# A change to a kernel

A Trainium2 kernel in Tile. Each change is traced through the code before it is run; then its result is given, and at the end why.

## The inputs

From the reference program:

~~~python
D_MODEL = 1024
BATCH = 1
SEQ = 1024
DEPTH = 1
GRID_W = 64
CTX_LEN = 256
N_FOURIER_GROUPS = 4
FOURIER_GROUP_W = 128
FOURIER_W = N_FOURIER_GROUPS * FOURIER_GROUP_W
N_HEADS = 8
QK_NOPE = 64
QK_ROPE = 32
HEAD_QK = QK_NOPE + QK_ROPE
V_DIM = 64
Q_LORA = 256
KV_LORA = 128
MLA_W = N_HEADS * V_DIM
N_BRANCH = 2
D_FF = 4 * D_MODEL
D_IN = FOURIER_W + Q_LORA + KV_LORA + QK_ROPE + N_BRANCH * D_MODEL
ROPE_THETA = 10000.0
Q_BLOCK = 128
EPS = 1e-6
kernel_name = "hybrid_fourier_mla_dit_block"
_drawn_inputs = setup_inputs
def setup_inputs(seed: int = 0) -> dict:
    key = jax.random.key(seed)
    ks = jax.random.split(key, 24)
    D, L = D_MODEL, DEPTH
    def w(k, shape, fan_in, mult=1.0):
        return jax.random.normal(k, shape, jnp.float32) * (mult * fan_in ** -0.5)
    def gain(k, shape):
        return 1.0 + 0.05 * jax.random.normal(k, shape, jnp.float32)
    return {
        "x": jax.random.normal(ks[0], (BATCH, SEQ, D), jnp.float32),
        "c": jax.random.normal(ks[1], (BATCH, D), jnp.float32),
        "ctx": jax.random.normal(ks[2], (BATCH, CTX_LEN, D), jnp.float32),
        "c_ctx": jax.random.normal(ks[3], (D,), jnp.float32),
        "ada_w": w(ks[4], (L, D, 6 * D), D, 0.5),
        "ada_b": 0.02 * jax.random.normal(ks[5], (L, 6 * D), jnp.float32),
        "norm1_g": gain(ks[6], (L, D)),
        "norm2_g": gain(ks[7], (L, D)),
        "w_in": w(ks[8], (L, D, D_IN), D),
        "b_gate": 0.02 * jax.random.normal(ks[9], (L, N_BRANCH * D), jnp.float32),
        "w_fourier": w(ks[10], (L, FOURIER_W, D), FOURIER_W),
        "q_norm_g": gain(ks[11], (L, Q_LORA)),
        "w_qb": w(ks[12], (L, Q_LORA, N_HEADS * HEAD_QK), Q_LORA),
        "kv_norm_g": gain(ks[13], (L, KV_LORA)),
        "w_kvb": w(ks[14], (L, KV_LORA, N_HEADS * (QK_NOPE + V_DIM)), KV_LORA),
        "q_gain": gain(ks[15], (L, HEAD_QK)),
        "k_gain": gain(ks[16], (L, HEAD_QK)),
        "w_mla_o": w(ks[17], (L, MLA_W, D), MLA_W),
        "w_out": w(ks[18], (L, D, D), D),
        "w_up": w(ks[19], (L, D, D_FF), D),
        "w_down": w(ks[20], (L, D_FF, D), D_FF),
    }
def setup_inputs(seed=0):
    import zlib
    import numpy as np
    out = dict(_drawn_inputs(seed))
    spreads = {}
    factors = {'ctx': 8.0,
     'c_ctx': 6.662,
     'norm1_g': 7.972,
     'b_gate': 23.109,
     'q_norm_g': 8.0,
     'w_qb': 3.945,
     'kv_norm_g': 8.0,
     'q_gain': 8.0,
     'k_gain': 8.0,
     'norm2_g': 4.965}
    for name, (base, spread) in spreads.items():
        noise = np.random.default_rng([zlib.crc32(name.encode()), seed]).standard_normal(out[name].shape)
        drawn = base * np.exp(spread * noise) if base else spread * noise
        out[name] = __import__('jax').numpy.asarray(drawn.astype(out[name].dtype))
    for name, factor in factors.items():
        out[name] = (out[name] * factor).astype(out[name].dtype)
    return out
~~~

## The kernel

This version passes the check below. Parts that the changes do not touch are left out, as marked.

~~~python
import math
from contextlib import ExitStack, nullcontext
import concourse.bass as bass
import concourse.tile as tile
from concourse import mybir
from concourse._compat import with_exitstack
from concourse.masks import make_identity
F32 = mybir.dt.float32
F32R = mybir.dt.float32r
F16 = mybir.dt.float16
BF16 = mybir.dt.bfloat16
I32 = mybir.dt.int32
AF = mybir.ActivationFunctionType
ALU = mybir.AluOpType
AX = mybir.AxisListType
P = 128
T = 1024
HF = 512
NC_ = 256
KB = 8
NH = 8
EPS = 1e-6
ADAB, N1G, N2G, BG, QNG, KVNG, QG, KG, KN = 0, 48, 56, 64, 80, 82, 83, 84, 85
LN_PS = 14.0 * math.log(2.0)
@with_exitstack
def hybrid_layer_kernel(ctx, tc, xT, ctxT, cvec, cctx, adaw, smalls, w_in, w_qb, w_kvk, w_kvv, w_fo, w_f64,
                        w_mo, w_out, w_up, w_dn, tab, cch, sch, cpos, spos, alt, out):
    nc = tc.nc
    cst = ctx.enter_context(tc.tile_pool(name="cst", bufs=1))
    heap = ctx.enter_context(tc.tile_pool(name="heap", bufs=1))
    ps = ctx.enter_context(tc.tile_pool(name="ps", bufs=1, space=bass.MemoryType.PSUM))
    dp = ctx.enter_context(tc.tile_pool(name="dp", bufs=1, space=bass.MemoryType.DRAM))
    cnt = [0]
    def nm(s):
        cnt[0] += 1
        return f"{s}{cnt[0]}"
    def U(shape=(P, HF), dt=F32):
        return heap.tile(list(shape), dt, name=nm("u"), tag="u", bufs=58)
    def Tm(shape=(P, HF), dt=F32):
        return heap.tile(list(shape), dt, name=nm("t"), tag="t", bufs=8)
    def AB(shape, dt=F32):
        return heap.tile(list(shape), dt, name=nm("ab"), tag="ab", bufs=5)
    PB = {"p0": 2, "p1": 2, "p2": 2, "p4": 2}
    CYC = ["p0", "p1", "p2", "p4"]
    cyc = [0]
    def PS(tag=None, shape=(P, HF)):
        if tag is None:
            tag = CYC[cyc[0] % 4]
            cyc[0] += 1
        return ps.tile(list(shape), F32, name=nm("ps"), tag=tag, bufs=PB[tag])
    def D(shape, dt=F32):
        return dp.tile(list(shape), dt, name=nm("d"))
    def f32(ap):
        return ap.bitcast(F32)
    def mm(o, l, r, start, stop):
        return nc.tensor.matmul(o, lhsT=l, rhs=r, start=start, stop=stop)
    def mm3(o, trip, start=True, stop=True):
        n = len(trip)
        m0 = None
        for i, (lh, ll, rh, rl) in enumerate(trip):
            m = mm(o, lh, rh, start and i == 0, False)
            m0 = m0 or m
            mm(o, lh, rl, False, False)
            mm(o, ll, rh, False, stop and i == n - 1)
        return m0.ins
    def tt(o, a, b, op, eng=None):
        (eng or nc.vector).tensor_tensor(out=o, in0=a, in1=b, op=op)
    def stt(o, a, s, b, op0, op1):
        nc.vector.scalar_tensor_tensor(out=o, in0=a, scalar=s, in1=b, op0=op0, op1=op1)
    def act(o, i, f, **k):
        nc.scalar.activation(out=o, in_=i, func=f, **k)
    def split(src, h, l, eng=None):
        act(h, src, AF.Copy)
        tt(l, src, f32(h), ALU.subtract, eng)
    def wsplit(src, rows=P, cols=T, eng=None):
        raw = heap.tile([rows, cols], F32, name=nm("wr"), tag="wr", bufs=2)
        nc.sync.dma_start(out=raw, in_=src)
        h = heap.tile([rows, cols], F32R, name=nm("wh"), tag="wh", bufs=3)
        l = heap.tile([rows, cols], F32R, name=nm("wl"), tag="wl", bufs=3)
        split(raw, h, l, eng)
        return h, l
    def rchain(pin, inv, rows, n, mk):
        v = mk((rows, n))
        nc.vector.tensor_scalar(out=v, in0=pin, scalar1=inv, scalar2=EPS, op0=ALU.mult, op1=ALU.add)
        y = mk((rows, n))
        act(y, v, AF.Abs_reciprocal_sqrt)
        s = mk((rows, n))
        act(s, y, AF.Square)
        stt(v, v, -0.5, s, ALU.mult, ALU.mult)
        stt(s, v, 1.5, y, ALU.add, ALU.mult)
        return s
    sm = cst.tile([P, 86], F32, name="sm")
    nc.sync.dma_start(out=sm, in_=smalls)
    ones = cst.tile([P, P], F32, name="ones")
    nc.vector.memset(ones, 1.0)
    onesr = cst.tile([P, P], F32R, name="onesr")
    act(onesr, ones, AF.Copy)
    ident = cst.tile([P, P], F32, name="ident")
    make_identity(nc, ident)
    adam = cst.tile([P, 48], F32, name="adam")
    adac = cst.tile([P, 16], F32, name="adac")
    ax = cst.tile([P, 8], F32, name="ax")
    ac = cst.tile([P, 8], F32, name="ac")
    ax2 = cst.tile([P, 8], F32, name="ax2")
    g1h = cst.tile([P, 8], F32, name="g1h")
    bg2 = cst.tile([P, 16], F32, name="bg2")
    nc.vector.tensor_scalar_mul(out=bg2, in0=sm[:, BG:BG + 16], scalar1=0.5)
    qgs = cst.tile([P, 1], F32, name="qgs")
    nc.vector.tensor_scalar_mul(out=qgs, in0=sm[:, QG:QG + 1], scalar1=96.0 ** -0.5)
    lnps = cst.tile([P, 1], F32, name="lnps")
    nc.vector.memset(lnps, LN_PS)
    selq = cst.tile([P, 15], F32, name="selq")
    nc.vector.memset(selq, 0.0)
    nc.vector.memset(selq[:, 7:8], 1.0)
    selk = cst.tile([P, 14], F32, name="selk")
    nc.vector.memset(selk, 0.0)
    nc.vector.memset(selk[0:64, 6:7], 1.0)
    nc.vector.memset(selk[64:128, 7:8], 1.0)
    def silu_of(src):
        s = heap.tile([P, T], F32, name=nm("sil"), tag="sil", bufs=1)
        nc.sync.dma_start(out=s, in_=src.broadcast_to([P, T]))
        act(s, s, AF.Silu)
        return s
    def ada(sil, blk, col, mk="wr"):
        bias = sm[:, ADAB + blk:ADAB + blk + 1]
        if mk == "u":
            for i in range(2):
                raw = U()
                nc.sync.dma_start(out=raw, in_=adaw[blk][:, i * HF:(i + 1) * HF])
                junk = Tm((P, HF), BF16)
                nc.vector.tensor_tensor_reduce(out=junk, in0=raw, in1=sil[:, i * HF:(i + 1) * HF], scale=1.0,
                                               scalar=col if i else bias, op0=ALU.mult, op1=ALU.add, accum_out=col)
            return
        raw = AB((P, T)) if mk == "ab" else heap.tile([P, T], F32, name=nm("wr"), tag="wr", bufs=2)
        nc.sync.dma_start(out=raw, in_=adaw[blk])
        junk = Tm((P, T), BF16)
        nc.vector.tensor_tensor_reduce(out=junk, in0=raw, in1=sil, scale=1.0, scalar=bias,
                                       op0=ALU.mult, op1=ALU.add, accum_out=col)
    def stats_mm(o, sqs):
        for i, s in enumerate(sqs):
            mm(o, ones, s, i == 0, i == len(sqs) - 1)
    def modul(xk, a, R, b, h, l, n=HF, pool=False):
        t = Tm((P, n))
        stt(t, xk, a, R, ALU.mult, ALU.mult)
        if pool:
            act(t, t, AF.Identity, bias=b)
            split(t, h, l, nc.gpsimd)
            return
        act(h, t, AF.Identity, bias=b)
        stt(l, t, b, f32(h), ALU.add, ALU.subtract)
    gate_d = [[D([P, HF]) for _ in range(2)] for _ in range(16)]
    wq_d = [[D([96, HF]) for _ in range(2)] for _ in range(NH)]
    CN = [HF, HF, NC_]
# ... lines 154 to 156 left out
    rk_d = [D([8, CN[c]]) for c in range(3)]
    p_d = [D([P, 514]) for _ in range(2)] + [D([4, 514])]
    q_d = [D([P, HF]) for _ in range(2)]
    sil = silu_of(cvec)
    hxh = [[None, None] for _ in range(KB)]
    hxl = [[None, None] for _ in range(KB)]
    def x_load(half, k):
        x = U()
        nc.sync.dma_start(out=x, in_=xT[k][:, half * HF:(half + 1) * HF])
        return x
    def x_sq(pst, x, k):
        sq = Tm()
        act(sq, x, AF.Square)
        mm(pst, ones, sq, k == 0, k == KB - 1)
    def hx_make(k, half, xs, R, pool):
        h, l = U(dt=F32R), U(dt=F32R)
        modul(xs[k], ax[:, k:k + 1], R, adam[:, k:k + 1], h, l, pool=pool)
        hxh[k][half], hxl[k][half] = h, l
    def ada1(k):
        ada(sil, 8 + k, adam[:, 8 + k:9 + k], "ab")
        stt(ax[:, k:k + 1], adam[:, 8 + k:9 + k], 1.0, sm[:, N1G + k:N1G + k + 1], ALU.add, ALU.mult)
        ada(sil, k, adam[:, k:k + 1], "ab")
    xs0, xs1 = [], []
    pst = PS("p2")
    for k in range(KB):
        xs0.append(x_load(0, k))
        x_sq(pst, xs0[k], k)
        if k % 4 == 3:
            ada1(k // 4)
    R0 = rchain(pst, 1.0 / T, P, HF, U)
    def usplit(src):
        hs, ls = [], []
        for i in range(2):
            raw = Tm()
            nc.sync.dma_start(out=raw, in_=src[:, i * HF:(i + 1) * HF])
            h, l = U(dt=F32R), U(dt=F32R)
            split(raw, h, l, nc.gpsimd)
            hs.append(h)
            ls.append(l)
        return [h[:, i * P:(i + 1) * P] for h in hs for i in range(4)], \
            [l[:, i * P:(i + 1) * P] for l in ls for i in range(4)]
    def wlist(w):
        return [w[0][:, k * P:(k + 1) * P] for k in range(KB)], [w[1][:, k * P:(k + 1) * P] for k in range(KB)]
    w4 = [wlist(wsplit(w_in[b], eng=nc.gpsimd)) for b in range(3)] + [usplit(w_in[3])]
    acc4 = [PS(t) for t in ("p0", "p0", "p1", "p1")]
    for k in range(KB):
        if k >= 2:
            ada1(k)
        hx_make(k, 0, xs0, R0, True)
        for b in range(4):
            wh, wl = w4[b]
            mm3(acc4[b], [(wh[k], wl[k], hxh[k][0], hxl[k][0])],
                k == 0, k == KB - 1)
        if k >= 2:
            for j in ([k - 2] if k < 6 else [2 * k - 8, 2 * k - 7]):
                xs1.append(x_load(1, j))
    pst = PS("p2")
    for k in range(KB):
        x_sq(pst, xs1[k], k)
    R1 = rchain(pst, 1.0 / T, P, HF, U)
    for k in range(KB):
        hx_make(k, 1, xs1, R1, k % 2 == 0)
    def blk_mm(o, w, ah, al):
        wh, wl = w if isinstance(w[0], list) else wlist(w)
        mm3(o, [(wh[k], wl[k], ah[k], al[k]) for k in range(len(ah))])
    hx_h = [[hxh[k][hf] for k in range(KB)] for hf in range(2)]
    hx_l = [[hxl[k][hf] for k in range(KB)] for hf in range(2)]
    kvl_h, kvl_l = [None] * 3, [None] * 3
    ql_h = [[None] * 2, [None] * 2]
    ql_l = [[None] * 2, [None] * 2]
    krsq = [None] * 3
    def kv_evac(pt, c):
        n = CN[c]
        raw = Tm((P, n))
        act(raw, pt[:, :n], AF.Copy)
        sq = Tm((P, n))
        act(sq, raw, AF.Square)
        pst = PS("p2")
        mm(pst[:, :n], ones, sq, True, True)
        R = rchain(pst[:, :n], 1.0 / P, P, n, Tm)
        stt(raw, raw, sm[:, KVNG:KVNG + 1], R, ALU.mult, ALU.mult)
        kvl_h[c], kvl_l[c] = U((P, n), F32R), U((P, n), F32R)
        split(raw, kvl_h[c], kvl_l[c])
    def kr_evac(pt, c):
        n = CN[c]
        sq = U((P, n))
        act(sq[64:96], pt[64:96, :n], AF.Square)
        krsq[c] = sq
        o = Tm((P, n))
        if c < 2:
            t2 = Tm((P, n))
            tb = Tm()
            nc.sync.dma_start(out=tb, in_=tab[:, c * HF:(c + 1) * HF])
            stt(o[64:96], pt[64:96, :n], sm[64:96, KG:KG + 1], tb[64:96], ALU.mult, ALU.mult)
            stt(t2[64:96], pt[96:128, :n], sm[96:128, KG:KG + 1], tb[96:128], ALU.mult, ALU.mult)
            tt(o[64:96], o[64:96], t2[64:96], ALU.add)
        else:
            nc.vector.tensor_scalar_mul(out=o[64:96], in0=pt[64:96, :n], scalar1=sm[64:96, KG:KG + 1])
        nc.sync.dma_start(out=kro_d[c], in_=o[64:96])
    def ql_evac(pts, c):
        raws, sqs = [], []
        for p in pts:
            raw = Tm()
            act(raw, p, AF.Copy)
            sq = Tm()
            act(sq, raw, AF.Square)
            raws.append(raw)
            sqs.append(sq)
        pst = PS("p2")
        stats_mm(pst, sqs)
        R = rchain(pst, 1.0 / 256, P, HF, Tm)
        for i in range(2):
            stt(raws[i], raws[i], sm[:, QNG + i:QNG + i + 1], R, ALU.mult, ALU.mult)
            ql_h[c][i], ql_l[c][i] = U(dt=F32R), U(dt=F32R)
            split(raws[i], ql_h[c][i], ql_l[c][i])
    kv_evac(acc4[0], 0)
    kr_evac(acc4[1], 0)
    ql_evac(acc4[2:4], 0)
    acc4 = []
    for b, t in enumerate(("p0", "p0", "p1", "p1")):
        p = PS(t)
        blk_mm(p, w4[b], hx_h[1], hx_l[1])
        acc4.append(p)
    kv_evac(acc4[0], 1)
    kr_evac(acc4[1], 1)
    ql_evac(acc4[2:4], 1)
    ccht = cst.tile([P, 65], F32, name="ccht")
    nc.sync.dma_start(out=ccht, in_=cch)
    scht = cst.tile([P, 64], F32, name="scht")
# ... lines 286 to 290 left out
    def gtag():
        gcyc[0] += 1
        return ("p0", "p1")[gcyc[0] % 2]
    def f_group(g):
        w = wsplit(w_in[4 + g])
        pts = []
# ... lines 297 to 303 left out
        p0 = pts[1]
# ... lines 305 to 309 left out
        pa, pb = PS("p2"), PS("p2")
# ... lines 311 to 327 left out
    def gate(i, after=(None, None)):
        w = wsplit(w_in[8 + i])
        for hf in range(2):
            p = PS("p4")
            with (tc.issue_after(after[hf]) if after[hf] is not None else nullcontext()):
                blk_mm(p, w, hx_h[hf], hx_l[hf])
            g = heap.tile([P, HF], F32, name=nm("g"), tag="g", bufs=1)
            act(g, p, AF.Tanh, scale=0.5, bias=bg2[:, i:i + 1])
            nc.sync.dma_start(out=gate_d[i][hf], in_=g)
    def dft_c():
# ... lines 338 to 345 left out
        raw = Tm((1, 514))
# ... lines 347 to 349 left out
        for m, (lo, hi) in enumerate(((0, 128), (128, 256), (256, 260))):
            M = hi - lo
# ... lines 352 to 361 left out
    def dft_s():
        th, tl = [], []
        for n in range(4):
            raw = Tm()
            nc.sync.dma_start(out=raw, in_=spos[n])
            h, l = U((P, HF), F32R), U((P, HF), F32R)
            split(raw, h, l)
            th.append(h)
            tl.append(l)
        for m in range(2):
            p = PS("p2")
            mm3(p, [(Bh[:, n, m * P:(m + 1) * P], Bl[:, n, m * P:(m + 1) * P], th[n], tl[n]) for n in range(4)])
            s = Tm()
            act(s, p, AF.Copy)
            nc.sync.dma_start(out=q_d[m], in_=s)
    def context():
        sc = silu_of(cctx)
        for k in range(KB):
            ada(sc, 8 + k, adac[:, 8 + k:9 + k], "u")
            stt(ac[:, k:k + 1], adac[:, 8 + k:9 + k], 1.0, sm[:, N1G + k:N1G + k + 1], ALU.add, ALU.mult)
            ada(sc, k, adac[:, k:k + 1], "u")
            yield
        cr = []
        pst = PS("p0")
        for j in range(4):
            c = U((P, 2, NC_))
            for i in range(2):
                nc.sync.dma_start(out=c[:, i], in_=ctxT[2 * j + i])
            cr.append(c)
            sq = Tm((P, 2, NC_))
            act(sq, c, AF.Square)
            for i in range(2):
                mm(pst[:, :NC_], ones, sq[:, i], j == 0 and i == 0, j == 3 and i == 1)
        R = rchain(pst[:, :NC_], 1.0 / T, P, NC_, Tm)
        yield
        hch, hcl = [], []
        for j in range(4):
            h, l = U((P, 2, NC_), F32R), U((P, 2, NC_), F32R)
            for i in range(2):
                k = 2 * j + i
                modul(cr[j][:, i], ac[:, k:k + 1], R, adac[:, k:k + 1], h[:, i], l[:, i], NC_)
                hch.append(h[:, i])
                hcl.append(l[:, i])
        for b, ev in ((0, kv_evac), (1, kr_evac)):
            w = wsplit(w_in[b])
            p = PS("p2")
            blk_mm(p[:, :NC_], w, hch, hcl)
            ev(p, 2)
            yield
    VT = [None] * 5
    inv8 = cst.tile([P, 8], F32, name="inv8")
    def kv_prep():
        wv = Tm()
        nc.sync.dma_start(out=wv, in_=w_kvv)
        sq = Tm()
        act(sq, wv, AF.Square, scale=sm[:, KVNG:KVNG + 1])
        s8 = cst.tile([P, 8], F32, name="s8")
        nc.vector.tensor_reduce(out=s8, in_=sq.rearrange("p (h d) -> p h d", d=64), op=ALU.add, axis=AX.X)
# ... lines 420 to 449 left out
        for c in range(3):
# ... lines 451 to 453 left out
            for pr in range(4):
                p = PS("p2")
                mm3(p[:, :n], [(wkh[:, pr * P:(pr + 1) * P], wkl[:, pr * P:(pr + 1) * P], kvl_h[c], kvl_l[c])])
                sq = Tm((P, n))
                act(sq, p[:, :n], AF.Square)
                mm(pst[0:8, :n], selk[:, 6 - 2 * pr:14 - 2 * pr], sq, False, pr == 3)
                w = Tm((P, n))
                nc.vector.tensor_scalar_mul(out=w, in0=p[:, :n], scalar1=sm[:, KN:KN + 1])
                nc.sync.dma_start(out=wk_d[pr][c], in_=w)
                if pr % 2 == 1:
                    yield
            r = rchain(pst[0:8, :n], 1.0 / 96, 8, n, Tm)
            nc.sync.dma_start(out=rk_d[c], in_=r)
    qmarks = []
    def q_prep():
        wqh, wql = [], []
        for i in range(4):
            raw = Tm()
            nc.sync.dma_start(out=raw, in_=w_qb[i])
            h, l = U(dt=F32R), U(dt=F32R)
            split(raw, h, l)
            wqh.append(h)
            wql.append(l)
        yield
        for c in range(2):
            pst = PS("p0")
            tb = Tm()
            nc.sync.dma_start(out=tb, in_=tab[:, c * HF:(c + 1) * HF])
            for h in range(NH):
                p = PS("p2")
                trip = []
                for kb in range(2):
                    o = (h % 2) * 256 + kb * P
                    trip.append((wqh[h // 2][:, o:o + P], wql[h // 2][:, o:o + P], ql_h[c][kb], ql_l[c][kb]))
                qmarks.append(mm3(p, trip))
                sq = Tm()
                act(sq[0:96], p[0:96], AF.Square)
                mm(pst[0:8], selq[0:96, 7 - h:15 - h], sq[0:96], h == 0, h == NH - 1)
                w = Tm()
                stt(w[0:96], p[0:96], qgs[0:96], tb[0:96], ALU.mult, ALU.mult)
                t2 = Tm()
                stt(t2[64:96], p[96:128], qgs[96:128], tb[96:128], ALU.mult, ALU.mult)
                tt(w[64:96], w[64:96], t2[64:96], ALU.add, nc.gpsimd)
                nc.sync.dma_start(out=wq_d[h][c], in_=w[0:96])
                if h % 2 == 1:
                    yield
            r = rchain(pst[0:8], 1.0 / 96, 8, HF, Tm)
            nc.sync.dma_start(out=rq_d[c], in_=r)
    def ada_rest():
        s = silu_of(cvec)
        for blk in range(16, 48):
            ada(s, blk, adam[:, blk:blk + 1], "u")
            yield
        stt(ax2, adam[:, 32:40], 1.0, sm[:, N2G:N2G + 8], ALU.add, ALU.mult)
        nc.vector.tensor_scalar_mul(out=g1h, in0=adam[:, 16:24], scalar1=0.5)
    cx = context()
    for g in range(4):
        f_group(g)
        next(cx)
        next(cx)
    for _ in cx:
        pass
    ag = ada_rest()
    dft_c()
    for _ in range(4):
        next(ag)
    dft_s()
    for gen in (kv_prep(), q_prep()):
        for _ in gen:
            next(ag, None)
            next(ag, None)
    khs = [[U((97, CN[c]), F32R) for c in range(3)] for _ in range(2)]
    kls = [[U((96, CN[c]), F32R) for c in range(3)] for _ in range(2)]
    for a in range(2):
        for c in range(3):
            for o in range(0, CN[c], P):
                act(khs[a][c][96:97, o:o + P], ones[96:97, :], AF.Copy)
    qhs = [[None, None] for _ in range(NH)]
    qls = [[None, None] for _ in range(NH)]
    nid = cst.tile([P, P], F32, name="nid")
    nc.vector.tensor_scalar_mul(out=nid, in0=ident, scalar1=-1.0)
    def hats(h):
        kh, kl = khs[h % 2], kls[h % 2]
        for c in range(3):
            n = CN[c]
            w = Tm((96, n))
            nc.sync.dma_start(out=w[0:64], in_=wk_d[h // 2][c][(h % 2) * 64:(h % 2) * 64 + 64, :])
            nc.sync.dma_start(out=w[64:96], in_=kro_d[c])
            r = Tm((96, n))
            nc.sync.dma_start(out=r, in_=rk_d[c][h:h + 1, :].broadcast_to([96, n]))
            tt(w, w, r, ALU.mult, nc.gpsimd)
            act(kh[c][0:96], w, AF.Copy)
            tt(kl[c], w, f32(kh[c][0:96]), ALU.subtract)
            yield
        for c in range(2):
            w = Tm((96, HF))
            nc.sync.dma_start(out=w, in_=wq_d[h][c])
            r = Tm((96, HF))
            nc.sync.dma_start(out=r, in_=rq_d[c][h:h + 1, :].broadcast_to([96, HF]))
            tt(w, w, r, ALU.mult, nc.gpsimd)
            qhs[h][c] = U((97, HF), F32R)
            qls[h][c] = U((96, HF), F32R)
            act(qhs[h][c][0:96], w, AF.Copy)
            tt(qls[h][c], w, f32(qhs[h][c][0:96]), ALU.subtract)
            yield
    def smax(h):
        kh = khs[h % 2]
        for c in range(2):
            mx = cst.tile([P, 4, 3], F32, name="mx", bufs=2)
            for qb in range(4):
                for kc in range(3):
                    n = CN[kc]
                    p = PS("p0")
                    mm(p[:, :n], qhs[h][c][0:96, qb * P:(qb + 1) * P], kh[kc][0:96], True, True)
                    nc.vector.reduce_max(out=mx[:, qb, kc:kc + 1], in_=p[:, :n], axis=AX.X)
                    yield
            m4 = cst.tile([P, 4], F32, name="m4", bufs=2)
            nc.vector.reduce_max(out=m4, in_=mx, axis=AX.X)
            dg = Tm((P, 4, P), F32R)
            tt(dg, nid.unsqueeze(1).broadcast_to([P, 4, P]), m4.unsqueeze(2).broadcast_to([P, 4, P]), ALU.mult)
            p = PS("p0")
            mm(p, onesr, dg.rearrange("p a b -> p (a b)"), True, True)
            act(qhs[h][c][96:97, :], p[96:97, :], AF.Copy)
            yield
    att = [None, None]
    at_d = [[D([P, HF]) for _ in range(2)] for _ in range(4)]
    attTh = [[None, None] for _ in range(4)]
    attTl = [[None, None] for _ in range(4)]
    ei = [0]
    marks = []
    def score(h, c, kb):
# ... lines 585 to 588 left out
        if kb in (0, 5):
# ... lines 590 to 594 left out
        pp = heap.tile([P, 2, HF], F16, name=nm("pp"), tag="pp", bufs=5)
# ... lines 596 to 604 left out
    def weigh(h, c, kb, pp, lo):
# ... lines 606 to 619 left out
        for j in range(2):
            rs = cst.tile([P, 2, 1], F32, name="rs", bufs=2)
# ... lines 622 to 630 left out
    def att_tr(cb, c):
        p = PS("p0")
        for qb in range(4):
            nc.tensor.transpose(out=p[:, qb * P:(qb + 1) * P], in_=att[c][:, qb, :], identity=ident)
        o = Tm()
        nc.vector.tensor_copy(out=o, in_=p)
        nc.sync.dma_start(out=at_d[cb][c], in_=o)
    for _ in hats(0):
        pass
    for _ in smax(0):
        pass
    steps = [(h, c, kb) for h in range(NH) for c in range(2) for kb in range(10)]
    pps = {}
    LH, LL = 1, 2
    def sides(h):
        yield from hats(h)
        yield from smax(h)
    side = None
    for n in range(len(steps) + LL):
# ... lines 650 to 658 left out
        if n >= LL:
            weigh(*steps[n - LL], pps.pop(n - LL), True)
        if n % 20 >= 1:
            next(side, None)
            if n % 20 < 14:
                next(side, None)
    for _ in ag:
        pass
    NB, NQ = 4, 4
    qm = [qmarks[4 * i // 2 % 16] for i in range(2 * NQ)]
    NG = 2 * (16 - NB - NQ)
    cm = [marks[j * 30 // NG] for j in range(NG)]
    gm = [None] * (2 * NB) + qm + cm
    for i in range(16):
        gate(i, gm[2 * i:2 * i + 2])
    for cb in range(4):
        for c in range(2):
            raw = Tm()
            nc.sync.dma_start(out=raw, in_=at_d[cb][c])
            attTh[cb][c], attTl[cb][c] = U(dt=F32R), U(dt=F32R)
            split(raw, attTh[cb][c], attTl[cb][c])
    Ph, Pl, Qh, Ql = [], [], [], []
    for src, M, n, hs, ls in ((p_d[0], P, 514, Ph, Pl), (p_d[1], P, 514, Ph, Pl), (p_d[2], 4, 514, Ph, Pl),
                              (q_d[0], P, HF, Qh, Ql), (q_d[1], P, HF, Qh, Ql)):
        raw = Tm((M, n))
        nc.sync.dma_start(out=raw, in_=src)
        h, l = U((M, n), F32R), U((M, n), F32R)
        split(raw, h, l)
        hs.append(h)
        ls.append(l)
    w64 = wsplit(w_f64, 4, T)
    yh = [[None, None] for _ in range(KB)]
    yl = [[None, None] for _ in range(KB)]
    for dpair in range(4):
        raw = heap.tile([P, 2, 512], F32, name=nm("wr"), tag="wr", bufs=2)
        nc.sync.dma_start(out=raw, in_=w_fo[dpair].rearrange("p (a c) -> p a c", a=2))
        weh = heap.tile([P, 2, 512], F32R, name=nm("wh"), tag="wh", bufs=3)
        wel = heap.tile([P, 2, 512], F32R, name=nm("wl"), tag="wl", bufs=3)
        for i, op in enumerate((ALU.add, ALU.subtract)):
            s = Tm()
            tt(s, raw[:, 0], raw[:, 1], op, nc.gpsimd)
            split(s, weh[:, i], wel[:, i])
        wo = wsplit(w_mo[dpair])
        for dd in range(2):
            d = 2 * dpair + dd
            us = Tm((P, 514))
            for c0, c1 in ((0, 258), (258, 514)):
                p = PS()
                o = p[:, 0:c1 - c0]
                trip = []
                for m in range(2):
                    w0 = dd * 256 + m * P
                    trip.append((weh[:, 0, w0:w0 + P], wel[:, 0, w0:w0 + P], Ph[m][:, c0:c1], Pl[m][:, c0:c1]))
                trip.append((w64[0][:, d * P:(d + 1) * P], w64[1][:, d * P:(d + 1) * P], Ph[2][:, c0:c1],
                             Pl[2][:, c0:c1]))
                mm3(o, trip)
                act(us[:, c0:c1], o, AF.Copy)
            pvv = PS()
            mm3(pvv, [(weh[:, 1, dd * 256 + m * P:dd * 256 + (m + 1) * P],
                       wel[:, 1, dd * 256 + m * P:dd * 256 + (m + 1) * P], Qh[m], Ql[m]) for m in range(2)])
            yf = [Tm(), Tm()]
            tt(yf[0], us[:, 0:512], pvv, ALU.subtract)
            tt(yf[1][:, 1:], us[:, 1:512], pvv[:, 1:], ALU.add)
            nc.vector.tensor_copy(out=yf[1][:, 0:1], in_=us[:, 512:513])
            for c in range(2):
                tf, ta = Tm(), Tm()
                nc.sync.dma_start(out=tf, in_=gate_d[d][c])
                nc.sync.dma_start(out=ta, in_=gate_d[8 + d][c])
                pa = PS()
                mm3(pa, [(wo[0][:, dd * 512 + kb * P:dd * 512 + (kb + 1) * P],
                          wo[1][:, dd * 512 + kb * P:dd * 512 + (kb + 1) * P], attTh[kb][c], attTl[kb][c])
                         for kb in range(4)])
                stt(tf, tf, 1.0, yf[c], ALU.add, ALU.mult)
                stt(ta, ta, 1.0, pa, ALU.add, ALU.mult)
                tt(tf, tf, ta, ALU.add)
                yh[d][c], yl[d][c] = U(dt=F32R), U(dt=F32R)
                split(tf, yh[d][c], yl[d][c])
    x1 = [[None, None] for _ in range(KB)]
    h2h = [[None] * KB, [None] * KB]
    h2l = [[None] * KB, [None] * KB]
    def out_proj(c):
        ss = AB((P, HF))
        for d in range(KB):
            w = wsplit(w_out[d])
            p = PS()
            blk_mm(p, w, [yh[k][c] for k in range(KB)], [yl[k][c] for k in range(KB)])
# ... lines 745 to 754 left out
        pst = PS()
        mm(pst, ones, ss, True, True)
        R = rchain(pst, 1.0 / T, P, HF, lambda s: AB(s))
        return R
    def h2_make(c, R):
        for k in range(KB):
            h, l = U(dt=F32R), U(dt=F32R)
            modul(x1[k][c], ax2[:, k:k + 1], R, adam[:, 24 + k:25 + k], h, l)
            h2h[c][k], h2l[c][k] = h, l
    for c in range(2):
        R = out_proj(c)
        h2_make(c, R)
    CH = 4
# ... lines 768 to 794 left out
def _layout(i):
# ... lines 796 to 807 left out
    def cols(v):
        return v.reshape(-1, 128).T
    def gcol(g):
        return np.concatenate([g, g[64:][rot]]).reshape(128, 1)
# ... lines 812 to 820 left out
    def tiles(bl):
        return np.stack([b.reshape(-1, 128, b.shape[1]).transpose(1, 0, 2).reshape(128, -1) for b in bl])
    o["w_in"] = tiles(blocks)
    q = a["w_qb"][0].reshape(256, 8, 96)
    q = np.concatenate([q, q[:, :, 64:][:, :, rot]], axis=2)
    q = q.reshape(2, 128, 4, 2, 128).transpose(2, 1, 3, 0, 4)
    o["w_qb"] = q.reshape(4, 128, 512)
    kvb = a["w_kvb"][0].reshape(128, 8, 128)
    o["w_kvk"] = kvb[:, :, :64].reshape(128, 512)
    o["w_kvv"] = kvb[:, :, 64:].reshape(128, 512)
    wf = a["w_fourier"][0].reshape(4, 128, 1024)
    wa = wf[:, :64].reshape(256, 1024)
    wb = np.concatenate([np.zeros((4, 1, 1024), f), wf[:, :64:-1]], axis=1).reshape(256, 1024)
# ... lines 834 to 843 left out
    col = np.tile(np.arange(64, dtype=f), 16)
# ... lines 845 to 854 left out
    cp[:, :513] = np.cos(2 * np.pi * ((n[:, None] * np.arange(513)) % 1024) / 1024)
    o["cpos"] = cp.astype(f).reshape(4, 128, 514)
    o["spos"] = np.sin(2 * np.pi * ((n[:, None] * n) % 1024) / 1024).astype(f).reshape(4, 128, 512)
    al = np.zeros((1, 514), f)
    al[0, :513] = 1.0 - 2.0 * (np.arange(513) % 2)
    o["alt"] = al
    return {k: np.ascontiguousarray(v) for k, v in o.items()}, perm
_NAMES = ["xT", "ctxT", "cvec", "cctx", "adaw", "smalls", "w_in", "w_qb", "w_kvk", "w_kvv", "w_fo", "w_f64", "w_mo",
          "w_out", "w_up", "w_dn", "tab", "cch", "sch", "cpos", "spos", "alt"]
def kernel(**inputs):
    import numpy as _np
    import concourse.bacc as _bacc
    import concourse.tile as _tile
    from concourse import mybir as _mybir
    from concourse.bass_utils import run_bass_kernel_spmd as _run
    laid, perm = _layout(inputs)
    nc = _bacc.Bacc("TRN2", target_bir_lowering=False, num_devices=1)
    arrays, args = {}, []
    for name in _NAMES:
        a = laid[name]
        arrays[f"in_{name}_dram"] = a
        args.append(nc.dram_tensor(f"in_{name}_dram", a.shape, _mybir.dt.from_np(a.dtype), kind="ExternalInput").ap())
    args.append(nc.dram_tensor("out_0_dram", (8, 128, 1024), _mybir.dt.float32, kind="ExternalOutput").ap())
    with _tile.TileContext(nc) as tc:
        hybrid_layer_kernel(tc, *args)
    r = _run(nc, [arrays], core_ids=[0])
    got = _np.asarray(r.results[0]["out_0_dram"]).reshape(1024, 1024)
    res = _np.empty((1, 1024, 1024), got.dtype)
    res[0, perm] = got.T
    return res
~~~

## The check

Each version is built for the chip and then run in the instruction-level simulator with its race detector on. The run must end, and the outputs must be finite and agree with the reference within bounds. A version can fail by a data race, a semaphore race, a deadlock, NaN or inf, wrong values, a read of memory that it has not written, or a refusal by the build. The simulator fills memory that was never written with NaN and refuses most reads of bytes that still belong to an earlier tile. Tile gives a tile its slot at its first write; tiles of one tag take their slots in the order in which the code first writes them, while other ready work may be reordered; a deadlock over slots is found when the kernel is built.

## Change 1, to the kernel above

~~~diff
--- before.py
+++ after.py
@@ -23,7 +23,7 @@
 ADAB, N1G, N2G, BG, QNG, KVNG, QG, KG, KN = 0, 48, 56, 64, 80, 82, 83, 84, 85
 LN_PS = 14.0 * math.log(2.0)
 @with_exitstack
-def hybrid_layer_kernel(ctx, tc, xT, ctxT, cvec, cctx, adaw, smalls, w_in, w_qb, w_kvk, w_kvv, w_fo, w_f64,
+def hybrid_layer_kernel(ctx, tc, xT, ctxT, cvec, cctx, adaw, smalls, w_in4, w_in, w_qb, w_kvk, w_kvv, w_fo, w_f64,
                         w_mo, w_out, w_up, w_dn, tab, cch, sch, cpos, spos, alt, out):
     nc = tc.nc
     cst = ctx.enter_context(tc.tile_pool(name="cst", bufs=1))
@@ -116,11 +116,6 @@
     nc.vector.memset(selk, 0.0)
     nc.vector.memset(selk[0:64, 6:7], 1.0)
     nc.vector.memset(selk[64:128, 7:8], 1.0)
-    def silu_of(src):
-        s = heap.tile([P, T], F32, name=nm("sil"), tag="sil", bufs=1)
-        nc.sync.dma_start(out=s, in_=src.broadcast_to([P, T]))
-        act(s, s, AF.Silu)
-        return s
     def ada(sil, blk, col, mk="wr"):
         bias = sm[:, ADAB + blk:ADAB + blk + 1]
         if mk == "u":
@@ -128,7 +123,7 @@
                 raw = U()
                 nc.sync.dma_start(out=raw, in_=adaw[blk][:, i * HF:(i + 1) * HF])
                 junk = Tm((P, HF), BF16)
-                nc.vector.tensor_tensor_reduce(out=junk, in0=raw, in1=sil[:, i * HF:(i + 1) * HF], scale=1.0,
+                nc.vector.tensor_tensor_reduce(out=junk, in0=raw, in1=sil[i], scale=1.0,
                                                scalar=col if i else bias, op0=ALU.mult, op1=ALU.add, accum_out=col)
             return
         raw = AB((P, T)) if mk == "ab" else heap.tile([P, T], F32, name=nm("wr"), tag="wr", bufs=2)
@@ -157,65 +152,72 @@
     rk_d = [D([8, CN[c]]) for c in range(3)]
     p_d = [D([P, 514]) for _ in range(2)] + [D([4, 514])]
     q_d = [D([P, HF]) for _ in range(2)]
-    sil = silu_of(cvec)
+    sil = heap.tile([P, T], F32, name="sil", tag="sil", bufs=1)
+    nc.sync.dma_start(out=sil, in_=cvec.broadcast_to([P, T]))
+    act(sil, sil, AF.Silu)
+    silc = U(), U()
     hxh = [[None, None] for _ in range(KB)]
     hxl = [[None, None] for _ in range(KB)]
     def x_load(half, k):
         x = U()
         nc.sync.dma_start(out=x, in_=xT[k][:, half * HF:(half + 1) * HF])
         return x
-    def x_sq(pst, x, k):
-        sq = Tm()
-        act(sq, x, AF.Square)
-        mm(pst, ones, sq, k == 0, k == KB - 1)
-    def hx_make(k, half, xs, R, pool):
+    def x_sq(pst, x, j):
+        sq = [Tm(), Tm()]
+        for i in range(2):
+            act(sq[i], x[i], AF.Square)
+        tt(sq[0], sq[0], sq[1], ALU.add)
+        mm(pst, ones, sq[0], j == 0, j == KB // 2 - 1)
+    def hx_make(k, half, pool):
         h, l = U(dt=F32R), U(dt=F32R)
-        modul(xs[k], ax[:, k:k + 1], R, adam[:, k:k + 1], h, l, pool=pool)
+        modul(xs[half][k], ax[:, k:k + 1], R01[half], adam[:, k:k + 1], h, l, pool=pool)
         hxh[k][half], hxl[k][half] = h, l
     def ada1(k):
         ada(sil, 8 + k, adam[:, 8 + k:9 + k], "ab")
         stt(ax[:, k:k + 1], adam[:, 8 + k:9 + k], 1.0, sm[:, N1G + k:N1G + k + 1], ALU.add, ALU.mult)
         ada(sil, k, adam[:, k:k + 1], "ab")
-    xs0, xs1 = [], []
-    pst = PS("p2")
+    wk8 = []
+    wpair = [None]
+    def wk_load(k):
+        raw = Tm()
+        nc.sync.dma_start(out=raw, in_=w_in4[k])
+        if k < 6:
+            if k % 2 == 0:
+                wpair[0] = (heap.tile([P, 2, HF], F32R, name=nm("wh"), tag="wh", bufs=3),
+                            heap.tile([P, 2, HF], F32R, name=nm("wl"), tag="wl", bufs=3))
+            h, l = wpair[0][0][:, k % 2], wpair[0][1][:, k % 2]
+        else:
+            h, l = U(dt=F32R), U(dt=F32R)
+        split(raw, h, l, nc.gpsimd)
+        wk8.append((h, l))
+    xs, R01 = [[], []], []
+    for half in range(2):
+        pst = PS("p2")
+        for j in range(KB // 2):
+            xs[half] += [x_load(half, 2 * j), x_load(half, 2 * j + 1)]
+            x_sq(pst, xs[half][2 * j:2 * j + 2], j)
+            if j == 1 and half == 0:
+                for i in range(2):
+                    nc.sync.dma_start(out=silc[i], in_=cctx[:, i * HF:(i + 1) * HF].broadcast_to([P, HF]))
+                    act(silc[i], silc[i], AF.Silu)
+            if j == 3:
+                ada1(half)
+                wk_load(half)
+        R01.append(rchain(pst, 1.0 / T, P, HF, U))
+    acc4 = [[PS(t) for t in ("p0", "p1", "p2", "p4")] for _ in range(2)]
     for k in range(KB):
-        xs0.append(x_load(0, k))
-        x_sq(pst, xs0[k], k)
-        if k % 4 == 3:
-            ada1(k // 4)
-    R0 = rchain(pst, 1.0 / T, P, HF, U)
-    def usplit(src):
-        hs, ls = [], []
-        for i in range(2):
-            raw = Tm()
-            nc.sync.dma_start(out=raw, in_=src[:, i * HF:(i + 1) * HF])
-            h, l = U(dt=F32R), U(dt=F32R)
-            split(raw, h, l, nc.gpsimd)
-            hs.append(h)
-            ls.append(l)
-        return [h[:, i * P:(i + 1) * P] for h in hs for i in range(4)], \
-            [l[:, i * P:(i + 1) * P] for l in ls for i in range(4)]
+        if k + 2 < KB:
+            ada1(k + 2)
+            wk_load(k + 2)
+        for half in range(2):
+            hx_make(k, half, half == 0)
+        for b in range(4):
+            wh, wl = wk8[k]
+            for half in range(2):
+                mm3(acc4[half][b], [(wh[:, b * P:(b + 1) * P], wl[:, b * P:(b + 1) * P], hxh[k][half], hxl[k][half])],
+                    k == 0, k == KB - 1)
     def wlist(w):
         return [w[0][:, k * P:(k + 1) * P] for k in range(KB)], [w[1][:, k * P:(k + 1) * P] for k in range(KB)]
-    w4 = [wlist(wsplit(w_in[b], eng=nc.gpsimd)) for b in range(3)] + [usplit(w_in[3])]
-    acc4 = [PS(t) for t in ("p0", "p0", "p1", "p1")]
-    for k in range(KB):
-        if k >= 2:
-            ada1(k)
-        hx_make(k, 0, xs0, R0, True)
-        for b in range(4):
-            wh, wl = w4[b]
-            mm3(acc4[b], [(wh[k], wl[k], hxh[k][0], hxl[k][0])],
-                k == 0, k == KB - 1)
-        if k >= 2:
-            for j in ([k - 2] if k < 6 else [2 * k - 8, 2 * k - 7]):
-                xs1.append(x_load(1, j))
-    pst = PS("p2")
-    for k in range(KB):
-        x_sq(pst, xs1[k], k)
-    R1 = rchain(pst, 1.0 / T, P, HF, U)
-    for k in range(KB):
-        hx_make(k, 1, xs1, R1, k % 2 == 0)
     def blk_mm(o, w, ah, al):
         wh, wl = w if isinstance(w[0], list) else wlist(w)
         mm3(o, [(wh[k], wl[k], ah[k], al[k]) for k in range(len(ah))])
@@ -269,17 +271,10 @@
             stt(raws[i], raws[i], sm[:, QNG + i:QNG + i + 1], R, ALU.mult, ALU.mult)
             ql_h[c][i], ql_l[c][i] = U(dt=F32R), U(dt=F32R)
             split(raws[i], ql_h[c][i], ql_l[c][i])
-    kv_evac(acc4[0], 0)
-    kr_evac(acc4[1], 0)
-    ql_evac(acc4[2:4], 0)
-    acc4 = []
-    for b, t in enumerate(("p0", "p0", "p1", "p1")):
-        p = PS(t)
-        blk_mm(p, w4[b], hx_h[1], hx_l[1])
-        acc4.append(p)
-    kv_evac(acc4[0], 1)
-    kr_evac(acc4[1], 1)
-    ql_evac(acc4[2:4], 1)
+    for c in range(2):
+        kv_evac(acc4[c][0], c)
+        kr_evac(acc4[c][1], c)
+        ql_evac(acc4[c][2:4], c)
     ccht = cst.tile([P, 65], F32, name="ccht")
     nc.sync.dma_start(out=ccht, in_=cch)
     scht = cst.tile([P, 64], F32, name="scht")
@@ -375,11 +370,10 @@
             act(s, p, AF.Copy)
             nc.sync.dma_start(out=q_d[m], in_=s)
     def context():
-        sc = silu_of(cctx)
         for k in range(KB):
-            ada(sc, 8 + k, adac[:, 8 + k:9 + k], "u")
+            ada(silc, 8 + k, adac[:, 8 + k:9 + k], "u")
             stt(ac[:, k:k + 1], adac[:, 8 + k:9 + k], 1.0, sm[:, N1G + k:N1G + k + 1], ALU.add, ALU.mult)
-            ada(sc, k, adac[:, k:k + 1], "u")
+            ada(silc, k, adac[:, k:k + 1], "u")
             yield
         cr = []
         pst = PS("p0")
@@ -458,7 +452,7 @@
                 act(sq, p[:, :n], AF.Square)
                 mm(pst[0:8, :n], selk[:, 6 - 2 * pr:14 - 2 * pr], sq, False, pr == 3)
                 w = Tm((P, n))
-                nc.vector.tensor_scalar_mul(out=w, in0=p[:, :n], scalar1=sm[:, KN:KN + 1])
+                act(w, p[:, :n], AF.Copy, scale=sm[:, KN:KN + 1])
                 nc.sync.dma_start(out=wk_d[pr][c], in_=w)
                 if pr % 2 == 1:
                     yield
@@ -500,9 +494,18 @@
             r = rchain(pst[0:8], 1.0 / 96, 8, HF, Tm)
             nc.sync.dma_start(out=rq_d[c], in_=r)
     def ada_rest():
-        s = silu_of(cvec)
         for blk in range(16, 48):
-            ada(s, blk, adam[:, blk:blk + 1], "u")
+            col = adam[:, blk:blk + 1]
+            if blk % 3 == 0:
+                pr = cst.tile([P, 2], F32, name="pr", bufs=2)
+                for i in range(2):
+                    raw = U()
+                    nc.sync.dma_start(out=raw, in_=adaw[blk][:, i * HF:(i + 1) * HF])
+                    tt(raw, raw, sil[:, i * HF:(i + 1) * HF], ALU.mult, nc.gpsimd)
+                    act(raw, raw, AF.Copy, accum_out=pr[:, i:i + 1])
+                stt(col, pr[:, 0:1], sm[:, ADAB + blk:ADAB + blk + 1], pr[:, 1:2], ALU.add, ALU.add)
+            else:
+                ada([sil[:, i * HF:(i + 1) * HF] for i in range(2)], blk, col, "u")
             yield
         stt(ax2, adam[:, 32:40], 1.0, sm[:, N2G:N2G + 8], ALU.add, ALU.mult)
         nc.vector.tensor_scalar_mul(out=g1h, in0=adam[:, 16:24], scalar1=0.5)
@@ -520,7 +523,6 @@
     dft_s()
     for gen in (kv_prep(), q_prep()):
         for _ in gen:
-            next(ag, None)
             next(ag, None)
     khs = [[U((97, CN[c]), F32R) for c in range(3)] for _ in range(2)]
     kls = [[U((96, CN[c]), F32R) for c in range(3)] for _ in range(2)]
@@ -636,9 +638,9 @@
         nc.vector.tensor_copy(out=o, in_=p)
         nc.sync.dma_start(out=at_d[cb][c], in_=o)
     for _ in hats(0):
-        pass
+        next(ag, None)
     for _ in smax(0):
-        pass
+        next(ag, None)
     steps = [(h, c, kb) for h in range(NH) for c in range(2) for kb in range(10)]
     pps = {}
     LH, LL = 1, 2
@@ -664,75 +666,96 @@
                 next(side, None)
     for _ in ag:
         pass
-    NB, NQ = 4, 4
+    NB, NQ = 5, 3
     qm = [qmarks[4 * i // 2 % 16] for i in range(2 * NQ)]
     NG = 2 * (16 - NB - NQ)
-    cm = [marks[j * 30 // NG] for j in range(NG)]
+    cm = [marks[j * 26 // NG] for j in range(NG)]
     gm = [None] * (2 * NB) + qm + cm
     for i in range(16):
         gate(i, gm[2 * i:2 * i + 2])
+    Ph, Pl, Qh, Ql = [], [], [], []
+    for src, n, hs, ls in ((p_d[0], 514, Ph, Pl), (p_d[1], 514, Ph, Pl), (q_d[0], HF, Qh, Ql), (q_d[1], HF, Qh, Ql)):
+        raw = Tm((P, n))
+        nc.sync.dma_start(out=raw, in_=src)
+        h, l = U((P, n), F32R), U((P, n), F32R)
+        split(raw, h, l)
+        hs.append(h)
+        ls.append(l)
+    P4 = U((P, 514), F32R)
+    W4 = U(dt=F32R), U(dt=F32R)
+    for o, n in ((P4, 514), (W4[0], HF), (W4[1], HF)):
+        for i in range(0, n, P):
+            act(o[0:68, i:min(n, i + P)], ones[0:68, 0:min(P, n - i)], AF.Copy, scale=0.0)
+    raw = Tm((4, 514))
+    nc.sync.dma_start(out=raw, in_=p_d[2])
+    act(P4[0:4], raw, AF.Copy)
+    act(P4[64:68], raw, AF.Copy)
+    tt(P4[32:36], raw, f32(P4[0:4]), ALU.subtract)
+    for i in range(2):
+        raw = Tm((4, HF))
+        nc.sync.dma_start(out=raw, in_=w_f64[:, i * HF:(i + 1) * HF])
+        act(W4[i][0:4], raw, AF.Copy)
+        act(W4[i][32:36], raw, AF.Copy)
+        tt(W4[i][64:68], raw, f32(W4[i][0:4]), ALU.subtract)
+    wf = [None] * 4
+    def wf_load(dp_):
+        raw = heap.tile([P, 2, 512], F32, name=nm("wr"), tag="wr", bufs=2)
+        nc.sync.dma_start(out=raw, in_=w_fo[dp_].rearrange("p (a c) -> p a c", a=2))
+        weh = heap.tile([P, 2, 512], F32R, name=nm("wh"), tag="wh", bufs=3)
+        wel = heap.tile([P, 2, 512], F32R, name=nm("wl"), tag="wl", bufs=3)
+        for i, op in enumerate((ALU.add, ALU.subtract)):
+            s = Tm()
+            tt(s, raw[:, 0], raw[:, 1], op, nc.gpsimd)
+            split(s, weh[:, i], wel[:, i])
+        wf[dp_] = weh, wel
+    def fmap(d, tag, mk):
+        if d % 2 == 0:
+            wf_load(d // 2)
+        weh, wel = wf[d // 2]
+        w0 = (d % 2) * 256
+        us = Tm((P, 514))
+        for c0, c1 in ((0, 258), (258, 514)):
+            p = PS(tag)
+            o = p[:, 0:c1 - c0]
+            mm3(o, [(weh[:, 0, w0 + m * P:w0 + (m + 1) * P], wel[:, 0, w0 + m * P:w0 + (m + 1) * P],
+                     Ph[m][:, c0:c1], Pl[m][:, c0:c1]) for m in range(2)], True, False)
+            mm(o, W4[d // 4][0:68, (d % 4) * P:(d % 4 + 1) * P], P4[0:68, c0:c1], False, True)
+            act(us[:, c0:c1], o, AF.Copy)
+        pvv = PS(tag)
+        mm3(pvv, [(weh[:, 1, w0 + m * P:w0 + (m + 1) * P], wel[:, 1, w0 + m * P:w0 + (m + 1) * P], Qh[m], Ql[m])
+                  for m in range(2)])
+        yf = [mk(), mk()]
+        tt(yf[0], us[:, 0:512], pvv, ALU.subtract)
+        tt(yf[1][:, 1:], us[:, 1:512], pvv[:, 1:], ALU.add)
+        nc.vector.tensor_copy(out=yf[1][:, 0:1], in_=us[:, 512:513])
+        return yf
+    NU = 4
+    yfs = [fmap(d, "p4", U) for d in range(NU)]
     for cb in range(4):
         for c in range(2):
             raw = Tm()
             nc.sync.dma_start(out=raw, in_=at_d[cb][c])
             attTh[cb][c], attTl[cb][c] = U(dt=F32R), U(dt=F32R)
             split(raw, attTh[cb][c], attTl[cb][c])
-    Ph, Pl, Qh, Ql = [], [], [], []
-    for src, M, n, hs, ls in ((p_d[0], P, 514, Ph, Pl), (p_d[1], P, 514, Ph, Pl), (p_d[2], 4, 514, Ph, Pl),
-                              (q_d[0], P, HF, Qh, Ql), (q_d[1], P, HF, Qh, Ql)):
-        raw = Tm((M, n))
-        nc.sync.dma_start(out=raw, in_=src)
-        h, l = U((M, n), F32R), U((M, n), F32R)
-        split(raw, h, l)
-        hs.append(h)
-        ls.append(l)
-    w64 = wsplit(w_f64, 4, T)
     yh = [[None, None] for _ in range(KB)]
     yl = [[None, None] for _ in range(KB)]
-    for dpair in range(4):
-        raw = heap.tile([P, 2, 512], F32, name=nm("wr"), tag="wr", bufs=2)
-        nc.sync.dma_start(out=raw, in_=w_fo[dpair].rearrange("p (a c) -> p a c", a=2))
-        weh = heap.tile([P, 2, 512], F32R, name=nm("wh"), tag="wh", bufs=3)
-        wel = heap.tile([P, 2, 512], F32R, name=nm("wl"), tag="wl", bufs=3)
-        for i, op in enumerate((ALU.add, ALU.subtract)):
-            s = Tm()
-            tt(s, raw[:, 0], raw[:, 1], op, nc.gpsimd)
-            split(s, weh[:, i], wel[:, i])
-        wo = wsplit(w_mo[dpair])
-        for dd in range(2):
-            d = 2 * dpair + dd
-            us = Tm((P, 514))
-            for c0, c1 in ((0, 258), (258, 514)):
-                p = PS()
-                o = p[:, 0:c1 - c0]
-                trip = []
-                for m in range(2):
-                    w0 = dd * 256 + m * P
-                    trip.append((weh[:, 0, w0:w0 + P], wel[:, 0, w0:w0 + P], Ph[m][:, c0:c1], Pl[m][:, c0:c1]))
-                trip.append((w64[0][:, d * P:(d + 1) * P], w64[1][:, d * P:(d + 1) * P], Ph[2][:, c0:c1],
-                             Pl[2][:, c0:c1]))
-                mm3(o, trip)
-                act(us[:, c0:c1], o, AF.Copy)
-            pvv = PS()
-            mm3(pvv, [(weh[:, 1, dd * 256 + m * P:dd * 256 + (m + 1) * P],
-                       wel[:, 1, dd * 256 + m * P:dd * 256 + (m + 1) * P], Qh[m], Ql[m]) for m in range(2)])
-            yf = [Tm(), Tm()]
-            tt(yf[0], us[:, 0:512], pvv, ALU.subtract)
-            tt(yf[1][:, 1:], us[:, 1:512], pvv[:, 1:], ALU.add)
-            nc.vector.tensor_copy(out=yf[1][:, 0:1], in_=us[:, 512:513])
-            for c in range(2):
-                tf, ta = Tm(), Tm()
-                nc.sync.dma_start(out=tf, in_=gate_d[d][c])
-                nc.sync.dma_start(out=ta, in_=gate_d[8 + d][c])
-                pa = PS()
-                mm3(pa, [(wo[0][:, dd * 512 + kb * P:dd * 512 + (kb + 1) * P],
-                          wo[1][:, dd * 512 + kb * P:dd * 512 + (kb + 1) * P], attTh[kb][c], attTl[kb][c])
-                         for kb in range(4)])
-                stt(tf, tf, 1.0, yf[c], ALU.add, ALU.mult)
-                stt(ta, ta, 1.0, pa, ALU.add, ALU.mult)
-                tt(tf, tf, ta, ALU.add)
-                yh[d][c], yl[d][c] = U(dt=F32R), U(dt=F32R)
-                split(tf, yh[d][c], yl[d][c])
+    for d in range(KB):
+        if d % 2 == 0:
+            wo = wsplit(w_mo[d // 2])
+        w0 = (d % 2) * 512
+        yf = yfs[d] if d < NU else fmap(d, None, Tm)
+        for c in range(2):
+            tf, ta = Tm(), Tm()
+            nc.sync.dma_start(out=tf, in_=gate_d[d][c])
+            nc.sync.dma_start(out=ta, in_=gate_d[8 + d][c])
+            pa = PS()
+            mm3(pa, [(wo[0][:, w0 + kb * P:w0 + (kb + 1) * P], wo[1][:, w0 + kb * P:w0 + (kb + 1) * P],
+                      attTh[kb][c], attTl[kb][c]) for kb in range(4)])
+            stt(tf, tf, 1.0, yf[c], ALU.add, ALU.mult)
+            stt(ta, ta, 1.0, pa, ALU.add, ALU.mult)
+            tt(tf, tf, ta, ALU.add)
+            yh[d][c], yl[d][c] = U(dt=F32R), U(dt=F32R)
+            split(tf, yh[d][c], yl[d][c])
     x1 = [[None, None] for _ in range(KB)]
     h2h = [[None] * KB, [None] * KB]
     h2l = [[None] * KB, [None] * KB]
@@ -821,6 +844,7 @@
     def tiles(bl):
         return np.stack([b.reshape(-1, 128, b.shape[1]).transpose(1, 0, 2).reshape(128, -1) for b in bl])
     o["w_in"] = tiles(blocks)
+    o["w_in4"] = o["w_in"][:4].reshape(4, 128, 8, 128).transpose(2, 1, 0, 3).reshape(8, 128, 512)
     q = a["w_qb"][0].reshape(256, 8, 96)
     q = np.concatenate([q, q[:, :, 64:][:, :, rot]], axis=2)
     q = q.reshape(2, 128, 4, 2, 128).transpose(2, 1, 3, 0, 4)
@@ -859,7 +883,7 @@
     al[0, :513] = 1.0 - 2.0 * (np.arange(513) % 2)
     o["alt"] = al
     return {k: np.ascontiguousarray(v) for k, v in o.items()}, perm
-_NAMES = ["xT", "ctxT", "cvec", "cctx", "adaw", "smalls", "w_in", "w_qb", "w_kvk", "w_kvv", "w_fo", "w_f64", "w_mo",
+_NAMES = ["xT", "ctxT", "cvec", "cctx", "adaw", "smalls", "w_in4", "w_in", "w_qb", "w_kvk", "w_kvv", "w_fo", "w_f64", "w_mo",
           "w_out", "w_up", "w_dn", "tab", "cch", "sch", "cpos", "spos", "alt"]
 def kernel(**inputs):
     import numpy as _np
~~~

### Trace

1. The diff, hunk by hunk.
 - Signature and `_NAMES`: a new input `w_in4`, placed before `w_in` in both.
 - `silu_of` goes. `sil` stays in the one "sil" slot, and `silc` is two "u" tiles. `ada(..., "u")` takes a list of halves.
 - Stage one: `x_sq` adds two squares before one matmul. `wk_load` fills "wh"/"wl" pairs or "u" tiles. Both halves accumulate together in eight PSUM tiles, two each of "p0", "p1", "p2", "p4". `usplit` and the per-half pass go.
 - Evacuation: `kv_evac`, `kr_evac`, `ql_evac` for c = 0, then c = 1, on `acc4[c]`.
 - `context` reads `silc`. `kv_prep` scales through ScalarE.
 - `ada_rest`: every third block uses GpSimd multiply and ScalarE `accum_out` into `pr`, and its pacing changes.
 - Gate marks: NB, NQ = 5, 3, and stride 26.
 - Fourier tail: `P4`, `W4`, `wf_load`, `fmap`, `yfs`.
 - `_layout`: `o["w_in4"]`.

2. Does `w_in4` hold the right weights? `w_in[b]` is [p, k*128+c]. `reshape(4, 128, 8, 128).transpose(2, 1, 0, 3)` gives (k, p, b, c), so `w_in4[k]` is [p, b*128+c]. The matmul reads `wh[:, b * P:(b + 1) * P]` of `wk8[k]`. The argument order matches `_NAMES`. This closes.

3. Weight slots. k = 0, 2, 4 each open one "wh" and one "wl" tile, three of three. k = 6, 7 use four "u" tiles. `ada1(k + 2)` and `wk_load(k + 2)` run for k = 0..5, so with the two initial calls all eight exist; `wk8[7]` is loaded at k = 5. The next "wh" tile comes in `f_group`, after the loop. This closes.

4. Statistics. For j = 0..3 the tiles 2j and 2j+1 are squared and added, and `mm(pst, ones, sq[0], j == 0, j == KB // 2 - 1)` starts at 0 and stops at 3. The sum over 8 blocks is complete. The "u" count: 2 `silc`, 16 x, 2 R, 32 hx and 4 weights make 56 even without releasing any x, and the `rchain` temporaries and the x tiles are released on the way. No shortage appears.

5. PSUM in stage one. `PB` gives two slots per tag, eight banks. The "p2" tiles in order of first write are `pst` of half 0, `pst` of half 1, `acc4[0][2]`, `acc4[1][2]`. Both `pst` tiles are read last by `tensor_scalar` in `rchain`, before the first product that needs `R01`. At k = 0 the order is b = 0 (both halves), b = 1, b = 2, b = 3, and each accumulator gets a free slot. Each has its own bank, with start only at its k = 0 matmul, so no `first_mm` clears another group's bits; the Trainium skill's PSUM page makes that clearing bank-wide within the written quadrants. After k = 7 all eight slots are held.

6. Can the evacuation get a bank? The first call is `kv_evac(acc4[0][0], 0)`. It writes `raw` (tag "t") by `act(raw, pt[:, :n], AF.Copy)`, which releases one "p0" slot, then `sq` (tag "t"). Next come `pst = PS("p2")` and `mm(pst[:, :n], ones, sq, True, True)`. That first write needs a "p2" slot. Holders: `acc4[0][2]` and `acc4[1][2]`, two of two. The released "p0" slot does not serve tag "p2".

7. What releases `acc4[0][2]`? Its only reader is `act(raw, p, AF.Copy)` in `ql_evac(acc4[c][2:4], c)` for c = 0. In code that comes after `kv_evac` and `kr_evac`. Could it be moved ahead, since it does not read `pst`? Its output is `raw = Tm()`, tag "t". The "t" tiles first written from `kv_evac` onward are: kv `raw`, kv `sq`, then from `rchain(pst[:, :n], 1.0 / P, P, n, Tm)` the tiles v, y, s; then the `kr_evac` tiles `o`, `tb` and `t2`; then ql `raw`. Tiles of one tag are first written in code order, so ql `raw` must follow v.

8. v is written by `nc.vector.tensor_scalar(out=v, in0=pin, ...)`, with `pin` the `pst` slice. The chain is therefore: `pst` matmul waits for a "p2" slot; the slot waits for the Copy of `acc4[0][2]` into ql `raw`; ql `raw` waits behind v in tag "t"; v waits for the `pst` matmul. The other holder, `acc4[1][2]`, is read only by `ql_evac` for c = 1, later still. The ring has no exit. A larger number of free "t" slots does not matter, since the wait is on order.

9. Was the ring open before? The old accumulators were `("p0", "p0", "p1", "p1")`, and "p2" held only statistics tiles already read by `rchain`, so `PS("p2")` in `kv_evac` had slots. The removed per-half pass also kept just four accumulators live. The new tag tuple closes the ring.

10. `silc` and `context`. Written at half 0, j = 1, last read at k = 7 of `context`, before `cr` is allocated, so the two extra "u" tiles do not overlap the 8 context hats. `sil` is read by `ada_rest` and nothing else takes its slot. These close. The "u" use of `f_group` is left out and not judged.

11. `ada_rest`. Blocks 18, 21, ..., 45 multiply in place on GpSimd in SBUF, legal there. The Copy with `accum_out` writes `pr[:, i:i + 1]`, and `stt` adds the bias between both sums. `kv_prep` feeds a per-partition scale to ScalarE, an operand ACTIVATE takes. `q_prep` yields 9 times, `hats(0)` 5 and `smax(0)` 26, which with the first 4 exceeds the 33 calls needed, and `for _ in ag` remains a backstop.

12. Fourier tail. `P4` rows: 0–3 high, 32–35 low, 64–67 high. `W4` rows: 0–3 high, 32–35 high, 64–67 low. The product over 68 rows is hh + hl + lh, and the zero fill covers all other rows: for n = 514 the last i is 512 with width 2. Both SBUF inputs of each subtraction start at partition 0. The matmul follows `mm3(..., True, False)` and stops the group. This closes.

13. "u" in the tail. 8 P/Q tiles, 3 of `P4`/`W4`, 16 attention tiles and 28 y tiles after d = 6 make at most 55; `fmap(7)` ends the use of 10 of these before the last four. It fits 58. The mark indices reach 15 * 26 // 16 = 24, under the former maximum of 15 * 30 // 16 = 28.

14. Weighing: layout, sums, packed rows and slot counts close. The ring of steps 6–8 does not depend on a schedule and sits in the first evacuation, with every deciding line printed. It is met when slots are assigned, before any value is computed. The forecast is a deadlock over slots, between the "p2" statistics tile and the "t" order.

Verdict before the run: it deadlocks (chance of passing: 6 in 100).

### Result

The version deadlocked.

~~~text
DeadlockException: Deadlock detected!
Tile wh357_1182 (needed by I-1184, InstActivation from kernel.py::71) is waiting for a slot of tag 'wh' of pool 'heap' (bufs=3); all of that tag's slots are held by wh276_822, wh303_942, wh330_1062.
Tile wr423_1427 (needed by I-1428, InstDMACopy from kernel.py::77) is waiting for a slot of tag 'wr' of pool 'heap' (bufs=2); all of that tag's slots are held by wr356_1180, wr411_1377.
Tile ps224_698 (needed by I-699, InstMatmult from kernel.py::56) is waiting for a slot of tag 'p2' of pool 'ps' (bufs=2); all of that tag's slots are held by ps130_306, ps134_310.
Tile ps278_826 (needed by I-827, InstMatmult from kernel.py::56) is waiting for a slot of tag 'p1' of pool 'ps' (bufs=2); all of that tag's slots are held by ps129_305, ps133_309.
Tile ps307_973 (needed by I-974, InstMatmult from kernel.py::56) is waiting for a slot of tag 'p0' of pool 'ps' (bufs=2); all of that tag's slots are held by ps132_308, ps280_853.
If the tiles on a line above must be live at the same time, raise bufs= for their tag or give some of them another tag.
  line 902, in kernel: with _tile.TileContext(nc) as tc:
~~~

## Trying a fix

Steps 6 to 8 found this. ps224_698 is the statistics tile of the first `kv_evac`; its holders ps130_306 and ps134_310 are `acc4[0][2]` and `acc4[1][2]`, the two of tag "p2". The accumulator that `kv_evac` copies out first must be the one that frees a "p2" slot.

~~~diff
--- before.py
+++ after.py
@@ -205,5 +205,5 @@
                 wk_load(half)
         R01.append(rchain(pst, 1.0 / T, P, HF, U))
-    acc4 = [[PS(t) for t in ("p0", "p1", "p2", "p4")] for _ in range(2)]
+    acc4 = [[PS(t) for t in ("p2", "p1", "p0", "p4")] for _ in range(2)]
     for k in range(KB):
         if k + 2 < KB:
~~~

`kv_evac` copies `acc4[0][0]` to `raw`, which frees a "p2" slot before its own `pst` needs one. `rchain` frees that again for `ql_evac`, and the same holds for c = 1. The two stage-one `pst` tiles are read before the first product. All eight banks stay in use. The risk is what the deadlock hid: "u" slots in `f_group`, whose body is partly left out, ScalarE `accum_out` semantics and the packed tail rows. Chance of passing: 80 in 100.

The patched version passed the check.

The run confirms that the new tag order lets the build finish and the check pass; the patched version was not run on a chip. The patch cures the fault, and by the code gives up no bank and no part of the change. The try's "must be the one that frees a "p2" slot" is too strong: `pst` could instead use "p0", which the `raw` copy frees.

## Why change 1 failed

The deciding rule comes from the check's text: tiles of one tag are first written in code order, and a slot is taken at the first write. The two held slots of "p2" and the first-write order in "t" thus close the ring that the trace found. The old kernel had the same `PS("p2")`, but its accumulators sat in "p0" and "p1", so "p2" held only statistics tiles already read.

On a chip. The build stops while the instructions are being ordered, so no program exists and nothing reaches a chip.

The trace in hindsight. The trace's forecast was right, and steps 5 to 8 decided it.

Step 7 is false in one detail: "then the `kr_evac` tiles `o`, `tb` and `t2`". By first write the order is `tb` (its DMA), `o`, `t2`. All three still come after `v`, so the ring stands.

The counts of 56 and 55 "u" tiles, at least 44 calls (4, 9, 5 and 26, without those of `kv_prep`) against 33, and mark index 24 all recount. The failing build left open the doubts of steps 10 to 13; the patched version keeps those lines, so its pass settles them for the simulator only. No second fault showed. Steps 3 and 10 mention `f_group`, partly left out, but the ring does not rest on it.

To carry over. When live tiles fill all slots of a tag from which a later step takes a new tile, list who holds those slots when that step asks. Then check that for at least one holder the instructions that release it neither need the waiting tile nor write a tile that comes, in its own tag's first-write order, after one needing the waiting tile.
